# A change to a kernel

A Trainium2 kernel in raw Bass. Each change is traced through the code before it is run; then its result is given, and at the end why.

## The inputs

From the reference program:

~~~python
D_MODEL = 1024
BATCH = 1
SEQ = 512
DEPTH = 1
N_MOD = 6
EPS = 1e-6
GM_CHUNK = 128
GM_HEAD = 128
GM_GROUPS = D_MODEL // GM_HEAD
GM_WIDTH = GM_GROUPS * GM_HEAD
SSM_INNER = 2 * D_MODEL
SSM_HEAD_DIM = 64
SSM_HEADS = SSM_INNER // SSM_HEAD_DIM
SSM_GROUPS = 8
SSM_STATE = 128
SSM_CONV = 4
SSM_CHUNK = 128
CONV_DIM = SSM_INNER + 2 * SSM_GROUPS * SSM_STATE
D_FF = 4 * D_MODEL
IN_SIZES = (GM_WIDTH, GM_WIDTH, SSM_INNER, CONV_DIM, SSM_HEADS, D_MODEL, D_MODEL)
IN_WIDTH = sum(IN_SIZES)
CHUNK = 64
D_MIX = D_MODEL
D_POOL = D_MIX // 2
POOL_WINDOWS = (2, 4, 8, 16)
N_POOL_GROUPS = len(POOL_WINDOWS)
POOL_GROUP = D_POOL // N_POOL_GROUPS
D_RWKV = D_MIX - D_POOL
RWKV_HEAD = 64
N_RWKV_HEADS = D_RWKV // RWKV_HEAD
DECAY_LORA = 64
AAA_LORA = 64
D_SHIFT = 3 * D_RWKV + DECAY_LORA + AAA_LORA
D_IN = 2 * D_POOL + D_SHIFT + D_RWKV
NORM_EPS = 1e-6
GN_EPS = 64e-5
_drawn_inputs = setup_inputs
def setup_inputs(seed=0):
    out = dict(first_inputs(seed))
    for name, value in second_inputs(seed + 1).items():
        if name != "x":
            out[name + "_2"] = value
    return out
def setup_inputs(seed=0):
    import zlib
    import numpy as np
    out = dict(_drawn_inputs(seed))
    spreads = {}
    factors = {'b_mod': 2.683,
     'gm_norm_w': 8.0,
     'gm_bs': 3.859,
     'conv_b': 8.0,
     'd_skip': 5.315,
     'ssm_norm_w': 5.3,
     'pool_scale_2': 3.527,
     'a0_2': 3.133,
     'k_k_2': 6.323,
     'gn_gain_2': 3.035,
     'gn_bias_2': 7.32}
    for name, (base, spread) in spreads.items():
        noise = np.random.default_rng([zlib.crc32(name.encode()), seed]).standard_normal(out[name].shape)
        drawn = base * np.exp(spread * noise) if base else spread * noise
        out[name] = jnp.asarray(drawn.astype(out[name].dtype))
    for name, factor in factors.items():
        out[name] = (out[name] * factor).astype(out[name].dtype)
    return out
~~~

## The kernel

This version passes the check below. Parts that the changes do not touch are left out, as marked.

~~~python
from contextlib import ExitStack
import concourse.bass as bass
from concourse import mybir
F32 = mybir.dt.float32
F32R = mybir.dt.float32r
BF16 = mybir.dt.bfloat16
U8 = mybir.dt.uint8
ALU = mybir.AluOpType
ACTF = mybir.ActivationFunctionType
P = 128
EM05 = 0.6065306597126334
T = 512
NC = 4
D = 1024
KT = 8
NEG = -1.0e30
DONE = object()
# ... lines 18 to 26 left out
def build_program(nc, A, out, blocks):
    ctx = ExitStack()
    def sb(name, shape, dt=F32, c=ctx):
        return c.enter_context(nc.sbuf_tensor(name, shape, dt))
    def sem(name):
        return ctx.enter_context(nc.semaphore(name))
    def region(kb, *tensors):
        with ExitStack() as c:
            if kb:
                sb(f"pad_{tensors[0][0]}", [P, kb * 256], F32, c)
            return [sb(*t, c=c) for t in tensors]
    XT = sb("XT", [P, KT, T])
    ident = sb("ident", [P, P])
    ones = sb("ones", [P, P])
    triu = sb("triu", [P, P])
# ... lines 42 to 47 stand in the diff
    pcC = sb("pcC", [P, 64])
    modc = sb("modc", [P, 48])
    opc = sb("opc", [P, 16])
    small = sb("small", [P, 64])
    cact = sb("cact", [P, 8])
    raw = [sb(f"raw{i}", [P, KT, 128]) for i in range(3)]
    whi = [sb(f"whi{i}", [P, KT, 128], F32R) for i in range(3)]
    wlo = [sb(f"wlo{i}", [P, KT, 128], F32R) for i in range(3)]
    Hh = sb("Hh", [P, KT, T], F32R)
    Hl = sb("Hl", [P, KT, T], F32R)
    tmp = [sb(f"tmp{i}", [P, T]) for i in range(3)]
# ... lines 59 to 81 left out
    wsT, wraw = region(74, ("wsT", [P, KT, P]), ("wraw", [P, KT, P]))
    GA, = region(82, ("GA", [P, KT, T]))
    GB, = region(32, ("GB", [P, KT, T]))
    R2h, R2l = region(48, ("R2h", [P, KT, T], F32R), ("R2l", [P, KT, T], F32R))
    YBh, YBl = region(0, ("YBh", [P, 16, T], F32R), ("YBl", [P, 16, T], F32R))
    mac = region(106, *((f"mac{i}", [P, P]) for i in range(4)))
    pr = region(64, *((f"pr{i}", [P, P]) for i in range(3)))
# ... lines 89 to 96 stand in the diff
    names2 += [(n, [P, T]) for n in ("Xx", "Tt", "Ww")]
    names2 += [(f"wk{i}", [P, T]) for i in range(5)]
    names2 += [("Y", [P, KT, T]), ("YT", [P, T]), ("GT", [P, T]), ("BO0", [P, T]), ("BO1", [P, T])]
    names2 += [("LR", [P, T]), ("WU", [P, T]), ("PW", [P, T])]
    names2 += [("Pb", [P, 8, P]), ("Sb", [P, 8, P]), ("CS", [P, 9, 64])]
# ... lines 102 to 113 left out
    PS = ctx.enter_context(nc.psum_tensor("PS", [P, 8, T], F32))
    BK = [PS[:, i, :] for i in range(8)]
# ... lines 116 to 136 left out
    rC = at
    def colr(name, m, n):
        tile, r0 = where[name]
        return (pcA, pcB, pcC)[tile][:, r0 + m:r0 + m + n]
# ... lines 141 to 144 left out
    def cols(w, c0, n=128, k0=0, kt=KT):
        return w[k0 * 128:(k0 + kt) * 128, c0:c0 + n].rearrange("(k p) n -> p k n", p=P)
    W_IN, W_MOD, W2 = A["w_in"][0], A["w_mod"][0], A["w_in_2"][0]
# ... lines 148 to 157 left out
    for kind in ("v", "u", "ga", "gb"):
# ... lines 159 to 176 left out
    for m in range(6):
        weight(("o7", m), cols(A["w_out_2"][0], m * 128, kt=7))
    weight(("o8", 0), A["w_out_2"][0][7 * 128:8 * 128, 0:768].rearrange("p (m n) -> p m n", n=P))
    for m in (6, 7):
        weight(("o7", m), cols(A["w_out_2"][0], m * 128))
    NT = len(tiles)
    def last_tile(name):
# ... lines 184 to 198 stand in the diff
    s_cx, s_ca, s_c3, s_ct, s_F = sem("s_cx"), sem("s_ca"), sem("s_taps"), sem("s_tanh"), sem("s_F")
    s_seg, s_tr, s_eb, s_sn, s_yi = sem("s_seg"), sem("s_tr"), sem("s_exp_rows"), sem("s_state_new"), sem("s_yi")
    s_dec, s_xn, s_xdt, s_xw, s_M, s_ch, s_st = (sem(n) for n in ("s_dec", "s_xn", "s_xdt", "s_xw", "s_M", "s_ch", "s_st"))
    s_ev, s_yb = sem("s_y_out"), sem("s_y_gated")
    s_ysq, s_ysum, s_yrt, s_yrec, s_ysp, s_yn = (sem(n) for n in ("s_ysq", "s_ysum", "s_yroot", "s_yrec", "s_yspread", "s_yn"))
    s_vg, s_vt, s_v = sem("s_vg"), sem("s_v_turned"), sem("s_v")
    s_wt, s_wsT, s_vsq, s_vn = sem("s_ws_turned"), sem("s_wsT"), sem("s_vsq"), sem("s_vn")
    s_ug, s_sg, s_sgq, s_ya = sem("s_ug"), sem("s_sgu"), sem("s_sgu_q"), sem("s_ya")
    s_gate = sem("s_gate")
    s_ma, s_mb, s_mm = sem("s_mix_a"), sem("s_mix_b"), sem("s_mix")
    s_xt, s_sq, s_acc, s_sums, s_sqrt, s_rstd = (sem(n) for n in ("s_xt", "s_sq", "s_acc", "s_sums", "s_sqrt", "s_rstd"))
    s_diag, s_spread, s_nb = sem("s_diag"), sem("s_spread"), sem("s_nb")
    s_relu, s_f2 = sem("s_relu"), sem("s_relu2")
    s_hi, s_lo = sem("s_split_hi"), sem("s_split_lo")
    B_YA, B_B2, B_B1, B_MX, B_H2, B_FF, B_H3, B_Y = 8, 16, 24, 32, 40, 48, 80, 88
    s_m2, s_xr, s_x2 = sem("s_masks"), sem("s_x_row"), sem("s_x2")
    s_pad, s_shift, s_lr = sem("s_pad"), sem("s_shift"), s_act
    s_dw, s_sgm, s_cs, s_dx, s_ip = sem("s_dw"), sem("s_sigm"), sem("s_cs"), sem("s_decay_exp"), sem("s_fx")
    s_kk, s_kq, s_hs, s_ks, s_keys = sem("s_kk"), sem("s_kq"), sem("s_hsum"), sem("s_ksqrt"), sem("s_keys")
    s_rec, s_bo = sem("s_rec"), sem("s_bonus")
    s_nt, s_nat = sem("s_nt"), sem("s_nat")
    s_id, s_gr, s_gc, s_avc, s_avd = (sem(n) for n in ("s_id", "s_gram", "s_gcopy", "s_av_act", "s_av_dve"))
    s_lw, s_ww, s_lx, s_xx = (sem(n) for n in ("s_lw", "s_ww", "s_lx", "s_xx"))
    s_q, s_qa, s_qd, s_p, s_pv, s_pe = (sem(n) for n in ("s_q", "s_q_act", "s_q_dve", "s_p", "s_p_act", "s_p_dve"))
    s_s, s_sc, s_sb, s_y, s_yc = (sem(n) for n in ("s_s", "s_sc", "s_sb", "s_y", "s_yc"))
    s_gm, s_gmd, s_gs, s_gn = (sem(n) for n in ("s_gm", "s_gmd", "s_gs", "s_gn"))
# ... lines 225 to 241 stand in the diff
    for m in range(8):
        turn(("v", m), s_vg, m + 1)
        if m > 0:
            turn(("vt", m - 1), s_v, m)
    turn(("vt", 7), s_v, 8)
    MODS = [(kind, m) for kind in ("u", "ga", "gb", "ba") for m in range(8)]
    for q, (kind, m) in enumerate(MODS):
# ... lines 249 to 258 left out
    for i, kind in enumerate(("b2", "b1")):
# ... lines 260 to 317 left out
    def pad_free(name):
        return pads[name][1]
    c3 = lambda ap: ap.rearrange("p (c t) -> p c t", c=NC)
    c8 = lambda ap: ap.rearrange("p (c t) -> p c t", c=8)
    two = lambda ap: ap.rearrange("p (a b t) -> p a b t", a=2, b=4)
# ... lines 323 to 328 stand in the diff
                sp.wait_ge(s_wlo, t - 2)
            kt = tiles[t].shape[1]
            sp.dma_start(raw[t % 3][:, 0:kt, :], tiles[t]).then_inc(s_raw[t % 3], 16)
        def load_mod(q):
            if q < 2:
                sp.wait_ge(s_yb, 16)
# ... lines 335 to 357 stand in the diff
                sp.dma_start(wraw[:, :, :], A["gm_ws"][0].rearrange("g i j -> i g j")).then_inc(s_par2, 16)
            if t in mod_after:
                load_mod(mod_after[t])
            if t == tile0[("lr", 0)] + 2:
                sp.wait_ge(s_relu, 1)
                sp.dma_start(Z["WU"][0:64, :], A["w_up_2"][0]).then_inc(s_par2, 16)
                sp.dma_start(Z["WU"][64:128, :], A["a_up_2"][0]).then_inc(s_par2, 16)
                sp.dma_start(Z["PW"][:, :].rearrange("p (g d) -> p g d", g=4),
                             A["pool_w_2"][0].rearrange("g c d -> c g d")).then_inc(s_par2, 16)
# ... lines 367 to 375 left out
    def pool_program(pool):
# ... lines 377 to 380 left out
        pool.memset(ones[:, :], 1.0).then_inc(s_const, 1)
        pool.wait_ge(s_const, 3)
        pool.affine_select(out=triu[:, :], in_=ones[:, :], compare_op=ALU.is_ge, fill=0.0, base=0,
                           pattern=[[1, P]], channel_multiplier=-1).then_inc(s_const, 1)
        pool.tensor_copy(identb[:, :], ident[:, :]).then_inc(s_const, 1)
        pool.memset(maskb[:, :], 0.0).then_inc(s_const, 1)
        pool.wait_ge(s_const, 6)
        pool.affine_select(out=maskb[:, :], in_=maskb[:, :], compare_op=ALU.is_ge, fill=NEG, base=0,
                           pattern=[[1, P]], channel_multiplier=-1).then_inc(s_const, 1)
        for i in range(3):
# ... lines 391 to 396 stand in the diff
            w = mbuf[q % 2]
            pool.wait_ge(s_mraw[q % 2], 16 * (q // 2 + 2))
            pool.tensor_tensor(w[:, :, :], w[:, :, :], cact[:, :].unsqueeze(2).to_broadcast([P, KT, P]),
                               ALU.mult).then_inc(s_pool, 1)
            own += 1
            for n in (4, 2):
                pool.wait_ge(s_pool, own)
                pool.tensor_tensor(w[:, 0:n, :], w[:, 0:n, :], w[:, n:2 * n, :], ALU.add).then_inc(s_pool, 1)
# ... lines 405 to 459 left out
        for m8, base, step, mult in ((M_LO, -1, -1, 1), (M_SU, -1, 1, -1), (M_U, 0, 1, -1)):
# ... lines 461 to 469 left out
    def pe_program(pe):
        side, main = [iter(())], [iter(())]
# ... lines 472 to 474 left out
        def drain():
            for _ in side[0]:
                pass
        def gemm(name, xh, xl, base=None, at=(), order=None):
            bank, fs, fv = ring[name]
            pe.wait_ge(fs, fv)
            first, end = tile0[name], last_tile(name)
            for t in range(first, end):
                s = t % 3
                kt = tiles[t].shape[1]
                pe.wait_ge(s_whi, t + 1)
                pe.wait_ge(s_wlo, t + 1)
                for k in (order or range(kt)):
                    kk = (t - first) * KT + k
                    at_k = order.index(k) if order else kk
                    if base is not None:
                        pe.wait_ge(s_hi, base + at_k + 1)
                        pe.wait_ge(s_lo, base + at_k + 1)
                    pe.matmul(bank[:, :], whi[s][:, k, :], xh[:, kk, :], start=kk == 0, stop=False)
                    pe.matmul(bank[:, :], whi[s][:, k, :], xl[:, kk, :], start=False, stop=False)
                    last = pe.matmul(bank[:, :], wlo[s][:, k, :], xh[:, kk, :], start=False,
                                     stop=t == end - 1 and k == (order or range(kt))[-1])
                    if k == (order or range(kt))[-1]:
                        last.then_inc(s_tile, 1)
# ... lines 499 to 561 stand in the diff
                    pe.matmul(BK[7][:, 0:128], triu[:, :], AA, start=True, stop=True)
                    pe.matmul(BK[7][:, 128:256], ones[:, :], AA, start=True, stop=True)
                    for c in range(NC):
                        for i in range(3):
                            ms = pe.matmul(BK[6][32 * i:32 * i + 32, c * 128:(c + 1) * 128], AA[:, c * 32:(c + 1) * 32],
                                           triu[:, :], start=True, stop=True)
                    ms.then_inc(s_dtt, 1)
                yield
        def ssd(g):
# ... lines 571 to 577 stand in the diff
                pe.matmul(h4(BK[3][:, :]), identb[:, :], maskb[:, :].unsqueeze(1).to_broadcast([P, 4, P]),
                          start=True, stop=False, skip_group_check=True)
                for h in range(4):
                    hh = 4 * g + h
                    ms = pe.matmul(BK[3][:, h * 128:(h + 1) * 128], sel3[:, hh:hh + 1].to_broadcast([96, P]),
# ... lines 583 to 643 left out
                yield
        def mod_total(q):
            bank, fs, fv = ring[("mod", q)]
            pe.wait_ge(fs, fv)
# ... lines 648 to 658 stand in the diff
            drain()
            side[0] = ssd(g)
        def v_turn(m):
            bank, fs, fv = ring[("vt", m)]
            pe.wait_ge(fs, fv)
            pe.wait_ge(s_vg, m + 1)
            for c in range(NC):
                tr = pe.transpose(bank[:, c * 128:(c + 1) * 128], tmp[m % 3][:, c * 128:(c + 1) * 128], ident[:, :])
            tr.then_inc(s_vt, 1)
# ... lines 668 to 676 left out
        for q in range(2):
            for j in range(4):
                tr = pe.transpose(BK[5 + q][:, j * 128:(j + 1) * 128], wraw[:, 4 * q + j, :], ident[:, :])
# ... lines 680 to 705 left out
        for q, (kind, m) in enumerate(MODS):
# ... lines 707 to 723 left out
        def sums(n, src, sq, ac):
            bank, fs, fv = ring[("sums", n)]
# ... lines 726 to 731 left out
        def spread(n, src):
            bank, fs, fv = ring[("spread", n)]
# ... lines 734 to 748 left out
        def low_rank(f, q, name):
            bank, fs, fv = ring[(name, f)]
# ... lines 751 to 753 left out
        def head_sums(name, src):
            bank, fs, fv = ring[name]
            pe.wait_ge(fs, fv)
            pe.matmul(bank[:, :], bd[:, :], src[:, :], start=True, stop=True).then_inc(s_hs, 1)
        def pooled(m):
            bank, fs, fv = ring[("pm", m)]
# ... lines 760 to 952 left out
        for m in range(6):
            bank, fs, fv = ring[("o8", m)]
# ... lines 955 to 957 left out
            last = pe.matmul(bank[:, :], wlo[s][:, m, :], Hh[:, 7, :], start=False, stop=True)
            last.then_inc(s_tile if m == 5 else s_o8, 1)
        def turned(c, q):
            bk = BK[(3, 4, 5, 6)[c]] if q == 0 else BK[(7, 0, 1, 3)[c]]
            for j in range(4):
                m = q * 4 + j
                tr = pe.transpose(bk[:, j * 128:(j + 1) * 128], XT[:, m, c * 128:(c + 1) * 128], ident[:, :])
# ... lines 965 to 977 left out
    def act_program(act):
        side, main = [iter(())], [iter(())]
# ... lines 980 to 983 left out
        def drain():
            for _ in side[0]:
                pass
        def hi(t):
            if t >= NT:
                return
            s = t % 3
            kt = tiles[t].shape[1]
            act.wait_ge(s_raw[s], 16 * (t // 3 + 1))
            if t >= 3:
                act.wait_ge(s_tile, t - 2)
            act.activation(whi[s][:, 0:kt, :], raw[s][:, 0:kt, :], ACTF.Copy).then_inc(s_whi, 1)
        def slot(name):
            for t in range(tile0[name], last_tile(name)):
                hi(t + 2)
# ... lines 999 to 1030 stand in the diff
                    act.wait_ge(s_tile, 1)
                    act.wait_ge(s_lo, 8)
                    act.activation(tmp[0][0:32, :], ring[("dt", 0)][0][0:32, :], ACTF.Copy).then_inc(s_dta, 1)
                if s == 2:
                    act.wait_ge(s_par2, N_BC)
                    act.activation(bc[:, 1, :], bc[:, 1, :], ACTF.Exp).then_inc(s_dta, 1)
                if s == 4:
                    act.wait_ge(s_dtv, 1)
                    act.activation(DT, SC, ACTF.Abs).then_inc(s_dta, 1)
# ... lines 1040 to 1070 left out
        def conv(q):
            g, j = divmod(q, 4)
            tile = (2 * g, 2 * g + 1, 16 + g, 24 + g)[j]
            a = tmp[1 + q % 2]
            for k in range(KT):
                if k == 0:
                    bank = bank_of(("cv", q))
                    if q >= 2:
                        act.wait_ge(s_c3, q - 1)
                    act.activation(xr[q % 2][:, 3:T + 3], bank[:, :], ACTF.Copy).then_inc(s_cx, 1)
                if k == 1:
                    if q == 0:
                        act.wait_ge(s_pc, 6)
                    elif q >= 2:
                        act.wait_ge(s_F, 6 * ((q - 2) // 4) + (q - 2) % 4 + 1)
                    act.activation(a[:, :], bank[:, :], ACTF.Identity, scale=cw(3, tile),
                                   bias=col("conv_b", tile)).then_inc(s_ca, 1)
                if k == 5:
                    act.wait_ge(s_c3, q + 1)
                    if g >= 2:
                        act.wait_ge(s_yb, 2 * g - 2)
                    act.activation(CF[g % 2][j][:, :], a[:, :], ACTF.Tanh).then_inc(s_ct, 1)
                yield
        def gate_z(i):
            g, j = divmod(i, 2)
            for k in range(KT):
                if k == 0:
                    bank = bank_of(("z", i))
                    if g >= 2:
                        act.wait_ge(s_yb, 2 * g - 2)
                    act.activation(CF[g % 2][4 + j][:, :], bank[:, :], ACTF.Tanh, scale=0.5).then_inc(s_ct, 1)
                yield
        def ssd(g):
            def decays(c, i):
                n = 4 * g + c
                if i == 0:
                    act.wait_ge(s_seg, n + 1)
                    if n == 0:
                        act.wait_ge(s_dtv, 6)
                    if n >= 2:
                        act.wait_ge(s_yi, n - 1)
                for h in (2 * i, 2 * i + 1):
                    cc = c * 32 + g * 4 + h
                    e = act.activation(dec[n % 2][:, h * 128:(h + 1) * 128], BK[3][:, h * 128:(h + 1) * 128], ACTF.Exp,
                                       bias=NCU[:, cc:cc + 1])
                if i == 1:
                    e.then_inc(s_dec, 1)
            def natural(c):
                n = 4 * g + c
                act.wait_ge(s_tr, n + 1)
                if n >= 2:
                    act.wait_ge(s_M, n - 1)
                act.activation(xn[n % 2][:, :], BK[4][:, :], ACTF.Copy).then_inc(s_xn, 1)
            for s in range(48):
                for c in range(NC):
                    if s == 10 * c + 1:
                        decays(c, 0)
                    if s == 10 * c + 2:
                        decays(c, 1)
                    if s == 10 * c + 3:
                        natural(c)
                yield
        def tile_steps(name, n):
            for k in range(n):
# ... lines 1135 to 1143 stand in the diff
            for j in range(2):
                tile_steps(("z", 2 * g + j), KT)
                main[0] = gate_z(2 * g + j)
            drain()
            side[0] = ssd(g)
        def v_copy(m):
            act.wait_ge(s_vt, m + 1)
            act.activation(V[:, :, m * 128:(m + 1) * 128], c3(ring[("vt", m)][0][:, :]), ACTF.Copy).then_inc(s_v, 1)
# ... lines 1152 to 1193 left out
        for kind, G in (("ga", GA), ("gb", GB)):
# ... lines 1195 to 1239 left out
        act.activation(small[:, 24:28], ring[("sums", 0)][0][:, 0:4], ACTF.Sqrt, bias=EPS,
                       scale=1.0 / D).then_inc(s_sqrt, 1)
# ... lines 1242 to 1246 left out
        for f in range(2):
# ... lines 1248 to 1261 left out
            for m in range(KT):
                slot(("f2", 8 * f + m))
                if f == 1:
                    act.wait_ge(s_xt, 16 + m + 1)
                    for i, to in enumerate((acc, rb)):
                        scale = 1.0 if i == 0 else col("final_norm_w", m)
# ... lines 1268 to 1276 left out
        act.activation(small[:, 24:28], ring[("sums", 1)][0][:, 0:4], ACTF.Sqrt, bias=EPS,
                       scale=1.0 / D).then_inc(s_sqrt, 1)
# ... lines 1279 to 1300 left out
        def low_rank(f, i):
# ... lines 1302 to 1304 left out
            act.activation((WSG, WA)[i][:, :], ring[(("dw", "da")[i], f)][0][:, :], ACTF.Sigmoid,
                           bias=col(("w0_2", "a0_2")[i], f)).then_inc(s_sgm, 1)
# ... lines 1307 to 1455 left out
        act.activation(small[:, 24:28], ring[("sums", 3)][0][:, 0:4], ACTF.Sqrt, bias=EPS,
                       scale=1.0 / D).then_inc(s_sqrt, 1)
# ... lines 1458 to 1461 left out
    def dve_program(v):
        side, main = [iter(())], [iter(())]
        nown = 0
        def own(ins):
            nonlocal nown
            ins.then_inc(s_dve, 1)
            nown += 1
# ... lines 1469 to 1472 left out
        def drain():
            for _ in side[0]:
                pass
        def lo(t):
            if t >= NT:
                return
            s = t % 3
            kt = tiles[t].shape[1]
            v.wait_ge(s_whi, t + 1)
            if t >= 3:
                v.wait_ge(s_tile, t - 2)
            v.tensor_tensor(wlo[s][:, 0:kt, :], raw[s][:, 0:kt, :], whi[s][:, 0:kt, :].bitcast(F32),
                            ALU.subtract).then_inc(s_wlo, 1)
        def slot(name):
            for t in range(tile0[name], last_tile(name)):
                lo(t + 2)
        def bank_of(name):
            v.wait_ge(s_tile, last_tile(name))
# ... lines 1491 to 1535 stand in the diff
        bcast = lambda i: bc[:, i, :].unsqueeze(1).to_broadcast([P, NC, 32])
        def dt_steps():
            for s in range(48):
# ... lines 1539 to 1545 stand in the diff
                if s == 6:
                    v.wait_ge(s_dta, 4)
                    v.tensor_scalar(CU, DT, 1.0, None, ALU.add).then_inc(s_dtv, 1)
                if s == 9:
                    v.wait_ge(s_dta, 5)
                    v.wait_ge(s_dtv, 2)
                    own(v.tensor_scalar(CU, CU, 1.0, None, ALU.subtract))
                    v.wait_ge(s_dve, nown)
                    own(v.tensor_scalar(NCU, CU, 0.0, None, ALU.is_equal))
                    v.wait_ge(s_dve, nown)
# ... lines 1556 to 1597 left out
        def conv(q):
            g, j = divmod(q, 4)
            tile = (2 * g, 2 * g + 1, 16 + g, 24 + g)[j]
            a, b, F = tmp[1 + q % 2], xr[q % 2], CF[g % 2][j]
            for k in range(KT):
                if k in (2, 3, 4):
                    tap = k - 2
                    if tap == 0:
                        v.wait_ge(s_cx, q + 1)
                        v.wait_ge(s_ca, q + 1)
                    else:
                        v.wait_ge(s_dve, nown_conv)
                    e = v.scalar_tensor_tensor(out=a[:, :], in0=b[:, tap:tap + T], scalar=cw(tap, tile), in1=a[:, :],
                                               op0=ALU.mult, op1=ALU.add)
                    if tap < 2:
                        own(e)
                        nown_conv = nown
                    else:
                        e.then_inc(s_c3, 1)
                if k == 7:
                    v.wait_ge(s_ct, 6 * g + j + 1)
                    v.scalar_tensor_tensor(out=F[:, :], in0=F[:, :], scalar=1.0, in1=a[:, :], op0=ALU.add,
                                           op1=ALU.mult).then_inc(s_F, 1)
                yield
        def gate_z(i):
            g, j = divmod(i, 2)
            F = CF[g % 2][4 + j]
            for k in range(KT):
                if k == 2:
                    v.wait_ge(s_ct, 6 * g + 5 + j)
                    v.scalar_tensor_tensor(out=F[:, :], in0=F[:, :], scalar=1.0, in1=ring[("z", i)][0][:, :], op0=ALU.add,
                                           op1=ALU.mult).then_inc(s_F, 1)
                yield
# ... lines 1631 to 1634 left out
        def ssd(g):
# ... lines 1636 to 1700 left out
                    gated(s - 46)
                yield
        def tile_steps(name, n, at=4):
            for k in range(n):
# ... lines 1705 to 1713 stand in the diff
            for j in range(2):
                tile_steps(("z", 2 * g + j), KT, 5)
                main[0] = gate_z(2 * g + j)
            drain()
            side[0] = ssd(g)
        for m in range(KT):
            tile_steps(("v", m), KT, 5)
# ... lines 1721 to 1755 left out
        for q, (kind, m) in enumerate(MODS[0:24]):
# ... lines 1757 to 1785 left out
        for i, kind in enumerate(("b2", "b1")):
            for m in range(KT):
# ... lines 1788 to 1797 left out
                else:
                    e.then_inc(s_mm, 1)
                    v.wait_ge(s_hi, B_MX + m + 1)
                    split_lo(R2l[:, m, :], GA[:, m, :], R2h[:, m, :]).then_inc(s_lo, 1)
        def add_square(to, b, sq, ac):
            v.wait_ge(s_sq, sq)
            if ac > 1:
                v.wait_ge(s_acc, ac - 1)
            v.tensor_tensor(to[:, :], to[:, :], b[:, :], ALU.add).then_inc(s_acc, 1)
# ... lines 1807 to 1813 stand in the diff
            if m > 0:
                add_square(acc, tmp[m % 3], m + 1, m)
        def diag(n, q, at):
            v.tensor_tensor(c3(q[:, :]), ident[:, :].unsqueeze(1).to_broadcast([P, NC, P]),
                            small[:, at:at + 4].unsqueeze(2).to_broadcast([P, NC, P]), ALU.mult).then_inc(s_diag, 1)
        def norm_splits(n, scale, bias):
# ... lines 1820 to 2166 left out
~~~

## The check

Each version is built for the chip and then run in the instruction-level simulator with its race detector on. The run must end, and the outputs must be finite and agree with the reference within bounds. A version can fail by a data race, a semaphore race, a deadlock, NaN or inf, wrong values, a read of memory that it has not written, or a refusal by the build. The simulator fills memory that was never written with NaN and refuses most reads of bytes that still belong to an earlier tile.

## Change 1, to the kernel above

~~~diff
--- before.py
+++ after.py
@@ -42,6 +42,7 @@
     identb = sb("identb", [P, P], BF16)
     maskb = sb("maskb", [P, P], BF16)
     sel3 = sb("sel3", [96, 32], BF16)
+    selc = sb("selc", [P, 2])
     dcol = sb("dcol", [P, 16])
     pcA = sb("pcA", [P, 128])
     pcB = sb("pcB", [P, 128])
@@ -89,8 +90,7 @@
     xnat, xs = region(0, ("xnat", [P, NC, D]), ("xs", [P, NC, D]))
     wm = region(32, *((f"wm{i}", [P, KT, 256]) for i in range(4)))
     wm += region(73, *((f"wm{i}", [P, KT, 256]) for i in range(4, 8)))
-    macc, = region(105, ("macc", [P, 256]))
-    mrow, = region(68, ("mrow", [1, 1024]))
+    mrow = region(68, *((f"mrow{i}", [P, 256]) for i in range(2)))
     names2 = [("KR0", [P, 2, T]), ("KR1", [P, 2, T]), ("bt0", [P, T]), ("bt1", [P, T]),
               ("kt0", [P, T]), ("kt1", [P, T]), ("VT", [P, T]), ("Vn", [P, T]), ("Bn", [P, T]), ("Kn", [P, T]),
               ("KA", [P, 4, 2, 2, 64]), ("QG", [P, 2, 4, 2, 64]), ("Rp", [P, 8, 64])]
@@ -184,15 +184,16 @@
         return tile0[name] + (2 if name[0] == "f2" else 1)
     N_PAR2 = 16 * 11
     N_BC, N_WS, N_W2 = N_PAR2 + 64, N_PAR2 + 80, N_PAR2 + 128
-    s_const, s_par, s_x, s_par2 = sem("s_const"), sem("s_par"), sem("s_x"), sem("s_par2")
+    s_const, s_par, s_par2 = sem("s_const"), sem("s_par"), sem("s_par2")
+    s_x = [sem(f"s_xl{c}") for c in range(NC)]
     s_wm = [sem(f"s_wm{i}") for i in range(8)]
     s_raw = [sem(f"s_raw{i}") for i in range(3)]
     s_mraw = s_wm[4:6]
     s_whi, s_wlo, s_tile = sem("s_whi"), sem("s_wlo"), sem("s_tile")
     s_dve, s_act, s_pool = sem("s_dve_own"), sem("s_act_own"), sem("s_pool_own")
     s_pt, s_pc = sem("s_par_turned"), sem("s_par_cols")
-    s_rx, s_xs, s_xt0 = sem("s_row_x"), sem("s_xs"), sem("s_xt0")
-    s_cact, s_mrow, s_macc, s_mt = sem("s_cact"), sem("s_mrow"), sem("s_macc"), sem("s_mod_sum")
+    s_rx, s_xt0, s_xrs, s_xsp = sem("s_row_x"), sem("s_xt0"), sem("s_x_rstd"), sem("s_x_spread")
+    s_cact, s_mrow, s_mt, s_ms = sem("s_cact"), sem("s_mrow"), sem("s_mod_rows"), sem("s_mod_sum")
     s_modc, s_hb, s_xtt = sem("s_modc"), sem("s_hb"), sem("s_x_turned")
     s_mac, s_mtot, s_mcol = sem("s_mac"), sem("s_mtot"), sem("s_mcol")
     s_dtt, s_dtv, s_dta = sem("s_dt_turned"), sem("s_dt_dve"), sem("s_dt_act")
@@ -225,17 +226,17 @@
     s_gt, s_pu, s_pg, s_pm, s_py = (sem(n) for n in ("s_gt", "s_pool_u", "s_pool_g", "s_pool_m", "s_pool_y"))
     s_xo, s_xg, s_o8 = sem("s_xo"), sem("s_xg"), sem("s_o8")
     s_ott, s_ot, s_od, s_out = sem("s_out_turned"), sem("s_ot_act"), sem("s_ot_dve"), sem("s_out")
-    ring, freed_by = {}, [(s_pc, 5)] * 3
+    ring, freed_by = {}, [(s_xt0, 8)] * 3
     def turn(name, sm, value, bank=None):
         b = len(ring) % 3 if bank is None else bank
         ring[name] = (BK[b], *freed_by[b])
         freed_by[b] = (sm, value)
     turn(("dt", 0), s_dta, 1)
+    dtT = BK[5]
+    MOD0 = [i for j in range(4) for i in (4 + j, j)]
     for q in range(32):
         g, j = divmod(q, 4)
         turn(("cv", q), s_ca, q + 1)
-        if q == 0:
-            turn(("dtT",), s_dtv, 1)
         if j == 3:
             for jj in range(2):
                 turn(("z", 2 * g + jj), s_F, 6 * g + 5 + jj)
@@ -323,6 +324,13 @@
     pair = lambda b: PS[:, b:b + 2, 0:256].rearrange("p a (b t) -> p a b t", b=4)
     h4 = lambda ap: ap.rearrange("p (h d) -> p h d", h=4)
     DT, AA, CU, NCU, EC, WE, EL, SC = (dts[:, i, :] for i in range(8))
+    FIRST = [(("cv", 2), [("cv", 0)]), (("cv", 3), [("cv", 1)]), (("z", 0), [("cv", 2)]), (("z", 1), [("cv", 3), ("z", 0)])]
+    def after(names, conv, gate_z):
+        gens = [conv(i) if kind == "cv" else gate_z(i) for kind, i in names]
+        for k in range(KT):
+            for gen in gens:
+                next(gen, DONE)
+            yield
     def sp_program(sp):
         def load(t):
             if t >= 3:
@@ -335,23 +343,35 @@
             else:
                 sp.wait_ge(s_mac, q - 1)
             sp.dma_start(mbuf[q % 2][:, :, :], cols(W_MOD, (16 + q) * 128)).then_inc(s_mraw[q % 2], 16)
+        def load_x(c):
+            sp.dma_start(xnat[:, c, :], A["x"][0, c * 128:(c + 1) * 128, :]).then_inc(s_x[c], 16)
+        def load_mod0(j):
+            for i in (4 + j, j):
+                sp.dma_start(wm[i][:, :, :], cols(W_MOD, i * 256, 256)).then_inc(s_wm[i], 16)
+        load_x(0)
+        load_x(1)
         for to, ap in fill1:
             sp.dma_start(to, ap).then_inc(s_par, 16)
-        for c in range(NC):
-            sp.dma_start(xnat[:, c, :], A["x"][0, c * 128:(c + 1) * 128, :]).then_inc(s_x, 16)
-        for i in range(8):
-            sp.dma_start(wm[i][:, :, :], cols(W_MOD, i * 256, 256)).then_inc(s_wm[i], 16)
-        for t in range(3):
-            load(t)
+        load_x(2)
+        load_x(3)
+        load_mod0(0)
+        load(0)
+        load(1)
+        load_mod0(1)
+        load(2)
         for to, ap in fill2:
             sp.dma_start(to, ap).then_inc(s_par2, 16)
+        load_mod0(2)
+        load_mod0(3)
+        for t in range(3, 6):
+            load(t)
         sp.wait_ge(s_pc, 5)
         for i, name in enumerate(("dt_bias", "a_log", "d_skip")):
             sp.dma_start(bc[:, i, :], A[name].to_broadcast([P, 32])).then_inc(s_par2, 16)
         sp.dma_start(bsb[:, :, :], A["gm_bs"].rearrange("a g i -> a (g i)").to_broadcast([P, D])
                      .rearrange("p (g i) -> p g i", g=KT)).then_inc(s_par2, 16)
         mod_after = {tile0[name] + 2: q for q, name in enumerate(MODS)}
-        for t in range(3, NT):
+        for t in range(6, NT):
             load(t)
             if t == tile0[("u", 0)] + 2:
                 sp.wait_ge(s_yb, 16)
@@ -391,6 +411,12 @@
             q = slice(32 * i, 32 * i + 32)
             pool.wait_ge(s_const, 7 + i)
             pool.tensor_copy(sel3[q, :], identb[q, q]).then_inc(s_const, 1)
+        pool.wait_ge(s_const, 10)
+        for i in range(2):
+            pool.tensor_tensor(selc[:, i:i + 1], ident[:, 64 * i:64 * i + 1], ident[:, 64 * i + 32:64 * i + 33],
+                               ALU.add).then_inc(s_const, 1)
+        pool.wait_ge(s_const, 12)
+        pool.tensor_tensor(selc[:, 0:1], selc[:, 0:1], selc[:, 1:2], ALU.add).then_inc(s_const, 1)
         own = 0
         pool.wait_ge(s_cact, 1)
         for q in range(32):
@@ -499,63 +525,97 @@
                     if k in at:
                         step()
             return bank
+        def x_turned(c):
+            pe.wait_ge(s_x[c], 16)
+            for m in range(KT):
+                if c == NC - 1 and m == KT - 1:
+                    pe.wait_ge(s_pc, 3)
+                tr = pe.transpose(BK[m][:, c * 128:(c + 1) * 128], xnat[:, c, m * 128:(m + 1) * 128], ident[:, :])
+                if c == NC - 1:
+                    tr.then_inc(s_xtt, 1)
         pe.wait_ge(s_const, 2)
+        x_turned(0)
+        x_turned(1)
         pe.wait_ge(s_par, 16 * 7)
-        pe.transpose(BK[1][:, :128], pr[1][:, :], ident[:, :]).then_inc(s_pt, 1)
-        pe.wait_ge(s_x, 64)
-        for m in range(KT):
-            bk = BK[3 + m % 2]
-            if m >= 2:
-                pe.wait_ge(s_xt0, m - 1)
-            for c in range(NC):
-                tr = pe.transpose(bk[:, c * 128:(c + 1) * 128], xnat[:, c, m * 128:(m + 1) * 128], ident[:, :])
-            tr.then_inc(s_xtt, 1)
+        pe.transpose(BK[7][:, 384:512], pr[1][:, :], ident[:, :]).then_inc(s_pt, 1)
+        x_turned(2)
+        x_turned(3)
+        pe.wait_ge(s_xrs, 1)
+        pe.wait_ge(s_xt0, 1)
+        for c in range(NC):
+            ms = pe.matmul(BK[7][:, c * 128:(c + 1) * 128], small[:, 4 + c:5 + c].to_broadcast([P, P]), ident[:, :],
+                           start=True, stop=True)
+        ms.then_inc(s_xsp, 1)
         pe.wait_ge(s_cact, 1)
-        pe.wait_ge(s_const, 3)
-        bk = BK[7]
-        for i in range(1, 8, 2):
-            row = BK[3 + i // 2]
-            if i == 1:
-                pe.wait_ge(s_xt0, 8)
-            pe.wait_ge(s_wm[i], 16)
+        pe.wait_ge(s_const, 13)
+        pe.wait_ge(s_xt0, 8)
+        def mod_rows(n):
+            if n >= 3:
+                pe.wait_ge(s_mrow, n - 2)
+            pe.wait_ge(s_wm[MOD0[n]], 16)
             for k in range(KT):
-                tr = pe.matmul(row[0:1, 0:256], cact[:, k:k + 1], wm[i][:, k, :], start=k == 0, stop=k == KT - 1)
-            tr.then_inc(s_mt, 1)
-            pe.wait_ge(s_macc, i // 2 + 1)
+                q = 32 * (k % 4)
+                ms = pe.matmul(BK[3 + n % 3][q:q + 32, 0:256], cact[:, k:k + 1].to_broadcast([P, 32]), wm[MOD0[n]][:, k, :],
+                               start=k < 4, stop=k >= 4)
+            ms.then_inc(s_mt, 1)
+        def mod_sums(n):
+            pe.wait_ge(s_mrow, n + 1)
             for j in range(2):
-                ms = pe.matmul(bk[:, 2 * i - 2 + j:2 * i - 1 + j], macc[:, j * 128:(j + 1) * 128], ones[:, 0:1],
+                ms = pe.matmul(BK[6][:, 2 * n + j:2 * n + j + 1], mrow[n % 2][:, j * 128:(j + 1) * 128], selc[:, 0:1],
                                start=True, stop=True)
-            ms.then_inc(s_mt, 1)
-        pe.wait_ge(s_mrow, 4)
-        for i in range(1, 8, 2):
-            for j in range(2):
-                q = (i // 2) * 256 + j * 128
-                ms = pe.matmul(bk[:, 2 * i + j:2 * i + j + 1], mrow[0:1, q:q + 128], ones[0:1, 0:1], start=True, stop=True)
-        ms.then_inc(s_mt, 1)
-        for m in range(KT):
-            bk = BK[5 + m % 2]
-            if m == 0:
-                pe.wait_ge(s_xs, 4)
-            else:
-                pe.wait_ge(s_hb, max(m - 1, 0)) if m >= 2 else None
-            for c in range(NC):
-                tr = pe.transpose(bk[:, c * 128:(c + 1) * 128], xs[:, c, m * 128:(m + 1) * 128], ident[:, :])
-            tr.then_inc(s_xtt, 1)
+            ms.then_inc(s_ms, 1)
+        def part(t, *ks):
+            bank = ring[(("dt", 0), ("cv", 0), ("cv", 1))[t]][0]
+            pe.wait_ge(s_whi, t + 1)
+            pe.wait_ge(s_wlo, t + 1)
+            for k in ks:
+                pe.wait_ge(s_hi, k + 1)
+                pe.wait_ge(s_lo, k + 1)
+                pe.matmul(bank[:, :], whi[t][:, k, :], Hh[:, k, :], start=k == 0, stop=False)
+                pe.matmul(bank[:, :], whi[t][:, k, :], Hl[:, k, :], start=False, stop=False)
+                last = pe.matmul(bank[:, :], wlo[t][:, k, :], Hh[:, k, :], start=False, stop=k == KT - 1)
+            if k == KT - 1:
+                last.then_inc(s_tile, 1)
+        mod_rows(0)
+        mod_rows(1)
+        mod_sums(0)
+        mod_sums(1)
+        part(0, 0, 1)
+        part(1, 0, 1)
+        mod_rows(2)
+        mod_rows(3)
+        mod_sums(2)
+        mod_sums(3)
+        part(0, 2, 3)
+        part(1, 2, 3)
+        mod_rows(4)
+        mod_rows(5)
+        part(2, 0, 1)
+        mod_sums(4)
+        mod_sums(5)
+        part(2, 2, 3)
+        mod_rows(6)
+        mod_rows(7)
+        part(0, 4, 5)
+        mod_sums(6)
+        mod_sums(7)
+        part(1, 4, 5)
+        part(2, 4, 5)
         pe.wait_ge(s_par2, N_PAR2)
-        pe.transpose(BK[0][:, :128], pr[0][:, :], ident[:, :]).then_inc(s_pt, 1)
-        pe.transpose(BK[2][:, :rC], pr[2][0:rC, :], ident[0:rC, 0:rC]).then_inc(s_pt, 1)
+        pe.transpose(BK[3][:, :128], pr[0][:, :], ident[:, :]).then_inc(s_pt, 1)
+        pe.transpose(BK[4][:, :rC], pr[2][0:rC, :], ident[0:rC, 0:rC]).then_inc(s_pt, 1)
+        for t in range(3):
+            part(t, 6, 7)
         def dt_steps():
             for s in range(48):
                 if s == 1:
-                    bank, fs, fv = ring[("dtT",)]
-                    pe.wait_ge(fs, fv)
                     pe.wait_ge(s_dta, 1)
                     for c in range(NC):
-                        tr = pe.transpose(bank[:, c * 32:(c + 1) * 32], tmp[0][0:32, c * 128:(c + 1) * 128],
+                        tr = pe.transpose(dtT[:, c * 32:(c + 1) * 32], tmp[0][0:32, c * 128:(c + 1) * 128],
                                           ident[0:32, 0:32])
                     tr.then_inc(s_dtt, 1)
                 if s == 16:
-                    pe.wait_ge(s_modc, 1)
+                    pe.wait_ge(s_modc, 8)
                     pe.wait_ge(s_hb, 8)
                     pe.wait_ge(s_dtv, 5)
                     pe.wait_ge(s_const, 4)
@@ -571,7 +631,7 @@
             F = CF[g % 2]
             def decay_sums(c):
                 n = 4 * g + c
-                pe.wait_ge(s_dec, n) if n > 0 else pe.wait_ge(s_hb, 8)
+                pe.wait_ge(s_dec, n) if n > 0 else pe.wait_ge(s_pc, 5)
                 if n == 0:
                     pe.wait_ge(s_const, 10)
                     pe.wait_ge(s_dta, 13)
@@ -648,11 +708,9 @@
             pe.wait_ge(s_mac, q + 1)
             pe.matmul(bank[:, 0:1], mac[q % 4][:, :], ones[:, 0:1], start=True, stop=True).then_inc(s_mtot, 1)
         ALL = range(KT)
-        pe.wait_ge(s_pc, 5)
-        gemm(("dt", 0), Hh, Hl, 0)
         side[0] = dt_steps()
         for g in range(8):
-            for j in range(4):
+            for j in range(0 if g else 2, 4):
                 gemm(("cv", 4 * g + j), Hh, Hl, None, ALL)
             for j in range(2):
                 gemm(("z", 2 * g + j), Hh, Hl, None, ALL)
@@ -999,32 +1057,37 @@
         def bank_of(name):
             act.wait_ge(s_tile, last_tile(name))
             return ring[name][0]
-        act.wait_ge(s_x, 64)
-        for c in range(NC):
+        def x_square(c):
+            act.wait_ge(s_x[c], 16)
             act.activation(xs[:, c, :], xnat[:, c, :], ACTF.Square, accum_out=small[:, 4 + c:5 + c]).then_inc(s_rx, 1)
+        x_square(0)
+        x_square(1)
+        act.wait_ge(s_pc, 3)
+        act.activation(cact[:, :], colr("c", 0, 8), ACTF.Silu).then_inc(s_cact, 1)
+        x_square(2)
+        x_square(3)
         act.wait_ge(s_rx, 4)
-        act.wait_ge(s_pc, 3)
         act.activation(small[:, 4:8], small[:, 4:8], ACTF.Sqrt, bias=EPS, scale=1.0 / D).then_inc(s_rx, 1)
-        act.wait_ge(s_pc, 1)
-        act.activation(cact[:, :], colr("c", 0, 8), ACTF.Silu).then_inc(s_cact, 1)
-        for m in range(KT):
-            act.wait_ge(s_xtt, m + 1)
-            act.activation(XT[:, m, :], BK[3 + m % 2][:, :], ACTF.Copy).then_inc(s_xt0, 1)
-        for i in range(4):
-            act.wait_ge(s_mt, 2 * i + 1)
-            act.activation(mrow[0:1, i * 256:i * 256 + 256], BK[3 + i][0:1, 0:256], ACTF.Copy).then_inc(s_mrow, 1)
-        hi(0)
-        hi(1)
-        for m in range(KT):
-            b = tmp[m % 3]
-            act.wait_ge(s_xtt, 8 + m + 1)
-            act.wait_ge(s_modc, 2)
-            if m >= 3:
-                act.wait_ge(s_lo, m - 2)
-            act.activation(b[:, :], BK[5 + m % 2][:, :], ACTF.Identity, scale=opc[:, m:m + 1],
-                           bias=modc[:, m:m + 1]).then_inc(s_hb, 1)
+        def mod_row(n):
+            act.wait_ge(s_mt, n + 1)
+            if n >= 2:
+                act.wait_ge(s_ms, n - 1)
+            act.activation(mrow[n % 2][:, :], BK[3 + n % 3][:, 0:256], ACTF.Copy).then_inc(s_mrow, 1)
+        def h_hi(m):
             act.wait_ge(s_hb, m + 1)
-            act.activation(Hh[:, m, :], b[:, :], ACTF.Copy).then_inc(s_hi, 1)
+            act.wait_ge(s_modc, 2 * (m // 2) + 2)
+            act.activation(Hh[:, m, :], tmp[m % 3][:, :], ACTF.Identity, bias=modc[:, m:m + 1]).then_inc(s_hi, 1)
+        for j in range(4):
+            mod_row(2 * j)
+            mod_row(2 * j + 1)
+            if j == 0:
+                hi(0)
+            if j == 1:
+                hi(2)
+            h_hi(2 * j)
+            if j == 0:
+                hi(1)
+            h_hi(2 * j + 1)
         def dt_steps():
             for s in range(48):
                 if s == 0:
@@ -1135,9 +1198,16 @@
                 step()
                 if k == 2:
                     slot(name)
-        slot(("dt", 0))
+        slot(("cv", 0))
+        slot(("cv", 1))
         side[0] = dt_steps()
-        for g in range(8):
+        for name, beside in FIRST:
+            main[0] = after(beside, conv, gate_z)
+            tile_steps(name, KT)
+        main[0] = gate_z(1)
+        drain()
+        side[0] = ssd(0)
+        for g in range(1, 8):
             for j in range(4):
                 tile_steps(("cv", 4 * g + j), KT)
                 main[0] = conv(4 * g + j)
@@ -1491,45 +1561,60 @@
             return ring[name][0]
         def split_lo(dst, src, hi):
             return v.tensor_tensor(dst, src, hi.bitcast(F32), ALU.subtract)
-        def cols_of(i, dst, n, scale):
-            v.tensor_scalar(dst[:, 0:n], BK[i][:, 0:n], scale, None, ALU.mult).then_inc(s_pc, 1)
-        v.wait_ge(s_pt, 1)
-        cols_of(1, pcB, 128, 1.0)
+        def cols_of(ps, dst, n, scale):
+            v.tensor_scalar(dst[:, 0:n], ps, scale, None, ALU.mult).then_inc(s_pc, 1)
         v.memset(small[:, 0:1], 1e-6).then_inc(s_pc, 1)
         v.memset(small[:, 1:2], 64e-5).then_inc(s_pc, 1)
+        v.wait_ge(s_pt, 1)
+        cols_of(BK[7][:, 384:512], pcB, 128, 1.0)
+        def x_copy(m):
+            v.wait_ge(s_xtt, m + 1)
+            v.tensor_copy(XT[:, m, :], BK[m][:, :]).then_inc(s_xt0, 1)
+        for m in (7, 0, 1, 2):
+            x_copy(m)
         v.wait_ge(s_rx, 5)
-        own(v.reciprocal(small[:, 4:8], small[:, 4:8]))
-        v.wait_ge(s_dve, nown)
-        for c in range(NC):
-            v.tensor_scalar(xs[:, c, :], xnat[:, c, :], small[:, 4 + c:5 + c], None, ALU.mult).then_inc(s_xs, 1)
-        v.wait_ge(s_cact, 1)
-        for i in range(0, 8, 2):
-            v.wait_ge(s_wm[i], 16)
-            if i > 0:
-                v.wait_ge(s_mt, i)
-            own(v.tensor_scalar(macc[:, :], wm[i][:, 0, :], cact[:, 0:1], None, ALU.mult))
-            for k in range(1, KT):
-                v.wait_ge(s_dve, nown)
-                e = v.scalar_tensor_tensor(out=macc[:, :], in0=wm[i][:, k, :], scalar=cact[:, k:k + 1], in1=macc[:, :],
-                                           op0=ALU.mult, op1=ALU.add)
-                if k < KT - 1:
-                    own(e)
-                else:
-                    e.then_inc(s_macc, 1)
-        v.wait_ge(s_mt, 9)
-        v.wait_ge(s_pc, 1)
-        v.tensor_tensor(modc[:, 0:16], BK[7][:, 0:16], colr("b_mod", 0, 16), ALU.add).then_inc(s_modc, 1)
-        v.wait_ge(s_modc, 1)
-        v.tensor_scalar(opc[:, 0:8], modc[:, 8:16], 1.0, None, ALU.add).then_inc(s_modc, 1)
-        lo(0)
-        lo(1)
-        for m in range(KT):
+        v.reciprocal(small[:, 4:8], small[:, 4:8]).then_inc(s_xrs, 1)
+        for m in (3, 4, 5, 6):
+            x_copy(m)
+        def h_cols(j):
+            v.wait_ge(s_ms, 2 * j + 1)
+            v.scalar_tensor_tensor(out=opc[:, 2 * j:2 * j + 2], in0=BK[6][:, 4 * j:4 * j + 2], scalar=1.0,
+                                   in1=colr("b_mod", 8 + 2 * j, 2), op0=ALU.add, op1=ALU.add).then_inc(s_modc, 1)
+            v.wait_ge(s_ms, 2 * j + 2)
+            v.tensor_tensor(modc[:, 2 * j:2 * j + 2], BK[6][:, 4 * j + 2:4 * j + 4], colr("b_mod", 2 * j, 2),
+                            ALU.add).then_inc(s_modc, 1)
+        def h_scaled(m):
+            v.wait_ge(s_modc, 2 * (m // 2) + 1)
+            if m == 0:
+                v.wait_ge(s_xsp, 1)
+            if m >= 3:
+                v.wait_ge(s_hi, m - 2)
+                v.wait_ge(s_lo, m - 2)
+            v.scalar_tensor_tensor(out=tmp[m % 3][:, :], in0=XT[:, m, :], scalar=opc[:, m:m + 1], in1=BK[7][:, :],
+                                   op0=ALU.mult, op1=ALU.mult).then_inc(s_hb, 1)
+        def h_lo(m):
             v.wait_ge(s_hi, m + 1)
-            split_lo(Hl[:, m, :], tmp[m % 3][:, :], Hh[:, m, :]).then_inc(s_lo, 1)
+            v.wait_ge(s_modc, 2 * (m // 2) + 2)
+            v.scalar_tensor_tensor(out=Hl[:, m, :], in0=tmp[m % 3][:, :], scalar=modc[:, m:m + 1],
+                                   in1=Hh[:, m, :].bitcast(F32), op0=ALU.add, op1=ALU.subtract).then_inc(s_lo, 1)
+        v.wait_ge(s_pc, 3)
+        v.wait_ge(s_xt0, 8)
+        for j in range(4):
+            h_cols(j)
+            h_scaled(2 * j)
+            h_scaled(2 * j + 1)
+            if j == 0:
+                lo(0)
+            if j == 1:
+                lo(2)
+            h_lo(2 * j)
+            if j == 0:
+                lo(1)
+            h_lo(2 * j + 1)
         v.wait_ge(s_pt, 2)
-        cols_of(0, pcA, 128, 0.5)
+        cols_of(BK[3][:, 0:128], pcA, 128, 0.5)
         v.wait_ge(s_pt, 3)
-        cols_of(2, pcC, rC, 1.0)
+        cols_of(BK[4][:, 0:rC], pcC, rC, 1.0)
         v.tensor_scalar(colr("conv_b", 0, 32), colr("conv_b", 0, 32), 0.5, None, ALU.mult).then_inc(s_pc, 1)
         v.tensor_scalar(colr("ssm_norm_w", 0, 16), colr("ssm_norm_w", 0, 16), 0.5, None, ALU.mult).then_inc(s_pc, 1)
         c4 = lambda ap: ap.rearrange("p (c h) -> p c h", c=NC)
@@ -1539,7 +1624,7 @@
                 if s == 2:
                     v.wait_ge(s_dtt, 1)
                     v.wait_ge(s_par2, N_BC)
-                    v.tensor_tensor(c4(SC), c4(ring[("dtT",)][0][:, 0:128]), bcast(0), ALU.add).then_inc(s_dtv, 1)
+                    v.tensor_tensor(c4(SC), c4(dtT[:, 0:128]), bcast(0), ALU.add).then_inc(s_dtv, 1)
                     for a in range(2):
                         q = slice(64 * a, 64 * a + 64)
                         own(v.tensor_copy(dcol[q, :], bc[q, 2, :].rearrange("p (m a) -> p a m", a=2)[:, a, :]))
@@ -1705,9 +1790,16 @@
                 step()
                 if k == at:
                     slot(name)
-        slot(("dt", 0))
+        slot(("cv", 0))
+        slot(("cv", 1))
         side[0] = dt_steps()
-        for g in range(8):
+        for name, beside in FIRST:
+            main[0] = after(beside, conv, gate_z)
+            tile_steps(name, KT, 5)
+        main[0] = gate_z(1)
+        drain()
+        side[0] = ssd(0)
+        for g in range(1, 8):
             for j in range(4):
                 tile_steps(("cv", 4 * g + j), KT, 5)
                 main[0] = conv(4 * g + j)
@@ -1807,7 +1899,7 @@
         for m in range(KT):
             slot(("wo", m))
             bank = bank_of(("wo", m))
-            v.wait_ge(s_xt0, m + 1)
+            v.wait_ge(s_xt0, 8)
             v.wait_ge(s_mcol, 32)
             v.scalar_tensor_tensor(out=XT[:, m, :], in0=bank[:, :], scalar=modc[:, 16 + m:17 + m], in1=XT[:, m, :],
                                    op0=ALU.mult, op1=ALU.add).then_inc(s_xt, 1)
~~~

### Trace

**Step 1. Hunks in order.**
- Buffers: `selc [P,2]` is added. `macc` goes. `mrow` becomes two `[P,256]` tiles at 68 KiB.
- Semaphores: `s_x` is split per chunk; `s_xrs`, `s_xsp`, `s_ms` are new; `s_xs`, `s_macc` go.
- Ring: initial release is `(s_xt0, 8)`, `dtT` is fixed at `BK[5]`, and the `("dtT",)` turn is removed.
- Helpers: `FIRST` and `after` run several generators in lockstep.
- SP: loads are reordered, and `load(3..5)` move ahead of the `s_pc` wait.
- Pool: `selc` is built, `s_const` 11 to 13.
- PE: x is transposed into banks 0-7, rstd is spread into bank 7, `mod_rows` use banks 3-5, `mod_sums` use bank 6, and `part` handles tiles 0-2. The waits at dt step 16 and in `decay_sums` change; g=0 starts at j=2.
- ACT and DVE: the prologue is rewritten, and g=0 goes through `FIRST`.
- DVE `wo`: waits for `s_xt0` 8.

**Step 2. selc and the row sums.** Ones is increment 3, triu 4, identb 5, maskb 6 and 7, and sel3 8 to 10. The two adds give 11 and 12, and the final add gives 13. Column 0 then holds ones at partitions 0, 32, 64 and 96. PE waits for 13. `mod_rows` writes quadrant `32*(k%4)` with `start=k < 4`. The Trainium skill's PSUM page says a first matmul clears only the quadrants it writes, so k=4 to 7 accumulate correctly. All 128 partitions of `mrow` are written, so no NaN meets a zero weight. `mrow` occupies 68 to 70 KiB, between pr (ending at 65.5) and wm4 (starting at 73).

**Step 3. The spread.** Stationary `small[:, 4+c]` broadcast times `ident` gives out[m,n] = rstd[n], which is what `h_scaled` multiplies by. Bank 7's old contents are read by `x_copy(7)`, which is the first `s_xt0`; `pe.wait_ge(s_xt0, 1)` orders that read. The reciprocal is ordered by `s_xrs`.

**Step 4. Bank 7 during the pcB copy.** PE writes pr into `BK[7][:, 384:512]`. DVE reads that after `s_pt` 1, while `x_turned(2)` at m=7 writes columns 256:384 with no wait for `s_pc` 3; that wait is only for c=3. The bytes are disjoint, but bank and quadrants are the same. `h_cols` is similar: it reads `BK[6][:, 0:2]` after `s_ms` 1 while `mod_sums(1)` may write columns 2:4. By the PSUM page this is a collision if the accesses coincide. It depends on timing, so it stays open as a possible fault.

**Step 5. SP order.** `load(3)`, `load(4)`, `load(5)` need `s_wlo` 1, 2, 3. These come from `lo(0)`, `lo(1)`, `lo(2)`, whose raw tiles are loaded earlier. The bc loads then wait for `s_pc` 5, which needs fill2, issued before. No cycle here.

**Step 6. Prologue counts.** `s_pc` is memset 1, memset 2, pcB 3, pcA 4, pcC 5, conv_b 6. ACT waits for 3 before reading `c`; PE's first transposes do not depend on ACT. `s_xtt` reaches 8 through c=3 only. `h_scaled(3)` reuses tmp[0] after `s_hi` 1 and `s_lo` 1. `part` waits for `s_hi` and `s_lo` k+1. Parts finish tiles 0, 1, 2 in order, so `s_tile` is 1, 2, 3.

**Step 7. Ring.** The banks are dt 0, cv0 1, cv1 2, cv2 0 (`s_dta` 1), cv3 1 (`s_ca` 1), z0 2 (`s_ca` 2), z1 0 (`s_ca` 3), cv4 1 (`s_ca` 4), cv5 2 (`s_F` 5). dtT in bank 5 follows `mod_sums(5)`, which had waited for `s_mrow` 6. Bank 6 is guarded by `s_modc` 8, bank 7 by `s_hb` 8, and banks 3 and 4 by `s_pc` 5.

**Step 8. First FIRST trips.** Beside cv2, conv(0) runs: ACT gives `s_cx` 1 and `s_ca` 1, DVE gives `s_c3` 1 at k=4, ACT gives `s_ct` 1 at k=5, and DVE gives `s_F` 1 at k=7. conv(1) beside cv3 and conv(2) beside z0 repeat this, so `s_c3`, `s_ct` and `s_F` are all 3. These trips run alone and complete.

**Step 9. The trip with two generators.** The last entry is `(("z", 1), [("cv", 3), ("z", 0)])`, and `after` advances both at each k. Do the counts still name the same events?

ACT:
- k=0: conv(3) writes xr, `s_cx` 4; `gate_z(0)` waits for tile z0, then its Tanh does `.then_inc(s_ct, 1)`, so `s_ct` is 4.
- k=1: `s_ca` 4.
- k=5: conv(3) does `act.wait_ge(s_c3, q + 1)`, which is 4, before the Tanh that would make `s_ct` 5.

DVE:
- k=2: conv(3) tap 0 waits for `s_cx` 4 and `s_ca` 4, which are met. Then `gate_z(0)` does `v.wait_ge(s_ct, 6 * g + 5 + j)`, which is 5.
- k=4: conv(3) tap 2 would make `s_c3` 4.

DVE at k=2 needs `s_ct` 5. ACT makes that only at k=5, after `s_c3` 4. DVE makes that only at k=4, behind its own blocked wait. Each engine's stream is in order, so neither moves.

**Step 10. Can another increment break it?** The printed increments of `s_ct` are the four conv and two gate Tanhs per group, matching the `6 * g` formulas. `gate_z(1)` follows on ACT after this `after` has finished, so it cannot supply the fifth. PE can finish z1 but does not increment `s_ct` or `s_c3` in printed lines. The side generator `dt_steps` is also on these engines and its printed increments are `s_dta`, `s_dtv` and own counters. The cycle stands.

**Step 11. Related order.** `s_F` would also shift: gate at k=2 would be 4 and conv(3) at k=7 would be 5. conv(5) waits for only 4 before overwriting tmp[2], but its tile sits behind PE's wait for `s_F` 5, which covers conv(3). PE's own `s_F` waits in `ssd` are left out and are not needed, because execution stops earlier.

**Step 12. Weighing.** The ACT/DVE cycle occurs on every schedule. The same-bank accesses of step 4 are earlier but depend on overlap and on how disjoint columns are judged, so they rank below it. The forecast is a hang in the first group, with DVE waiting on `s_tanh` for 5 and ACT on `s_taps` for 4.

Verdict before the run: it deadlocks (chance of passing: 4 in 100).

### Result

The version failed with a data race.

~~~text
PsumBankConflict: PSUM bank conflict (core 0): DVE READ(PS) and the earlier PE WRITE(PS) both use PSUM bank 7, partitions 0-31, and nothing orders them: the earlier instruction is PE instruction #25 and engine DVE is only synchronized with PE instructions through #17.
Prior Instruction I-1074 :  PE Matmult out=[dt.float32@PS_set+3840:[[4096, 128], [1, 128]]] in=[dt.float32@ident_set:[[128, 128], [1, 128]], dt.float32@xnat_set+2944:[[4096, 128], [1, 128]]] start_tensor_calc=True stop_tensor_calc=True is_transpose=True tile_size=(128, 128) tile_position=(0, 0) 
Current Instruction I-14206 : DVE TensorScalarPtr wait:S[s_par_turned]>=1 out=[dt.float32@pcB_set:[[128, 128], [1, 128]]] in=[dt.float32@PS_set+3968:[[4096, 128], [1, 128]], 1] op0=AluOpType.mult reverse0=False op1=AluOpType.bypass reverse1=False apply_transpose=False is_tensor_scalar_addr=False is_scalar_tensor_tensor=False is_tensor_tensor_scan=False negate_second_output=False  update:S[s_par_cols]++1
~~~

## Trying a fix

Step 4 found it: PE #25 is `x_turned(2)`'s m=7 write at PS+3840; the DVE read at PS+3968 fills `pcB`, and DVE knows PE only through #17. Mended alike: `h_cols` on bank 6. Step 9's hang, next in line, is mended by running `gate_z(0)` after `conv(3)`.

~~~diff
--- before.py
+++ after.py
@@ -325,5 +325,5 @@
     h4 = lambda ap: ap.rearrange("p (h d) -> p h d", h=4)
     DT, AA, CU, NCU, EC, WE, EL, SC = (dts[:, i, :] for i in range(8))
-    FIRST = [(("cv", 2), [("cv", 0)]), (("cv", 3), [("cv", 1)]), (("z", 0), [("cv", 2)]), (("z", 1), [("cv", 3), ("z", 0)])]
+    FIRST = [(("cv", 2), [("cv", 0)]), (("cv", 3), [("cv", 1)]), (("z", 0), [("cv", 2)]), (("z", 1), [("cv", 3)])]
     def after(names, conv, gate_z):
         gens = [conv(i) if kind == "cv" else gate_z(i) for kind, i in names]
@@ -529,5 +529,5 @@
             pe.wait_ge(s_x[c], 16)
             for m in range(KT):
-                if c == NC - 1 and m == KT - 1:
+                if c == NC - 2 and m == KT - 1:
                     pe.wait_ge(s_pc, 3)
                 tr = pe.transpose(BK[m][:, c * 128:(c + 1) * 128], xnat[:, c, m * 128:(m + 1) * 128], ident[:, :])
@@ -1205,5 +1205,5 @@
             main[0] = after(beside, conv, gate_z)
             tile_steps(name, KT)
-        main[0] = gate_z(1)
+        main[0] = after([("z", 0), ("z", 1)], conv, gate_z)
         drain()
         side[0] = ssd(0)
@@ -1578,8 +1578,7 @@
             x_copy(m)
         def h_cols(j):
-            v.wait_ge(s_ms, 2 * j + 1)
+            v.wait_ge(s_ms, 2 * j + 2)
             v.scalar_tensor_tensor(out=opc[:, 2 * j:2 * j + 2], in0=BK[6][:, 4 * j:4 * j + 2], scalar=1.0,
                                    in1=colr("b_mod", 8 + 2 * j, 2), op0=ALU.add, op1=ALU.add).then_inc(s_modc, 1)
-            v.wait_ge(s_ms, 2 * j + 2)
             v.tensor_tensor(modc[:, 2 * j:2 * j + 2], BK[6][:, 4 * j + 2:4 * j + 4], colr("b_mod", 2 * j, 2),
                             ALU.add).then_inc(s_modc, 1)
@@ -1797,5 +1796,5 @@
             main[0] = after(beside, conv, gate_z)
             tile_steps(name, KT, 5)
-        main[0] = gate_z(1)
+        main[0] = after([("z", 0), ("z", 1)], conv, gate_z)
         drain()
         side[0] = ssd(0)
~~~

PE now waits for `s_pc` 3 before its third write to bank 7, and `h_cols` reads bank 6 only after both sums of its pair; PE's next sums follow a `part` that waits for `s_lo`. `conv(3)` makes `s_ct` 4 and `s_F` 4, then the gates make 5 and 6. The later gate for z0 holds bank 2 into cv4, and left-out `ssd` waits on `s_F` remain the main risk. Chance of passing: 76 in 100.

The patched version passed the check.

The run confirms the three mends together, not each alone, in the simulator and not on a chip. They cure the faults. Given up are PE's start on chunk 2's last transpose beside the `pcB` copy, `opc` beside the second sum, and `gate_z(0)` beside z1. "third write to bank 7" is false: the pr transpose makes it the fourth. "next in line" is false too: `h_cols` comes before the gates.

## Why change 1 failed

The deciding rule is the Trainium skill's PSUM page: order by bank and quadrant, since disjoint columns still collide. Before the change pr was turned into `BK[1]`, which PE left alone until after `s_pc` 5, and DVE read the modulation sums only after `s_mt` 9, past the last write of those sums; PE's next printed writes to that bank, at dt step 16, waited for `s_modc` 1.

The second fault, mended in the same patch, was found by tracing alone. Two in-order engines that wait on each other in a cycle cannot move. Before the change `conv(3)` ran beside z0 and `gate_z(0)` beside z1, one generator at a time, so `s_ct` 4 and 5 kept their events.

A chip would be exposed to the first fault too: the page measures TensorE writes overlapping VectorE reads of one bank and quadrant as `PSUM_COLLISION` with mostly wrong reads, disjoint columns included. Whether these two overlap there was not run.

The trace in hindsight. Step 4 found the exact pair, then left it open because "It depends on timing". Step 12 ranked it below the later hang on that ground. It assumed, unchecked, that the pair had to coincide. The check has a race detector, and the printed waits give no edge in either direction, so the fault holds on every schedule; it also lies in the prologue, before `FIRST`.

Step 4's bank 6 suspicion was likewise real by the same rule: `h_cols` read after `s_ms` 1 while `mod_sums(1)` could write. The patched version waits for `s_ms` `2 * j + 2` before both reads. PE's later sums are held back by the `s_lo` waits in `part`, which follow `h_cols` in DVE's stream.

The cycle in steps 9 and 10 agrees with the printed waits, but the hang was not run. The patched version removes it: `gate_z(0)` runs with `gate_z(1)` after the trip of `conv(3)` on both engines.

To carry over. When one engine reads part of a PSUM bank that another engine keeps filling, check every read against every write in the same bank and quadrant, whatever their columns. Each pair needs an order: either the write waits for the read, as in the mend of bank 7, or the read waits for the write, as in the mend of bank 6. A pair with no order in the prologue is met before a hang reached later.
